# A change to a kernel

A Trainium2 kernel in raw Bass. Each change is traced through the code before it is run; then its result is given, and at the end why.

## The inputs

From the reference program:

~~~python
D_MODEL = 1024
BATCH = 1
SEQ = 1024
DEPTH = 1
DEC_BATCH = 8
DEC_SEQ = 4
PAST_LEN = 1024
PAGE_SIZE = 128
HEAD_DIM = 64
NSA_HEADS = 8
FOX_HEADS = 8
MIX_WIDTH = (NSA_HEADS + FOX_HEADS) * HEAD_DIM
NSA_KV_HEADS = 2
NSA_GROUP = NSA_HEADS // NSA_KV_HEADS
CMP_BLOCK = 32
CMP_STRIDE = 16
CMP_HIDDEN = 2 * HEAD_DIM
SLC_BLOCK = 64
N_SELECT = 16
WINDOW = 512
T5_BUCKETS = 32
T5_EXACT = T5_BUCKETS // 2
T5_MAX_DIST = 128
D_FF = -(-8 * D_MODEL // (3 * 256)) * 256
Q_BLOCK = 128
NORM_EPS = 1e-6
NEG_INF = -1e30
FORCE_SCORE = 1e4
FORGET_BIAS_INIT = 3.0
IN_SIZES = (NSA_HEADS * HEAD_DIM,) + (NSA_KV_HEADS * HEAD_DIM,) * 6 + (3 * NSA_HEADS,) + (FOX_HEADS * HEAD_DIM,) * 3 + (FOX_HEADS,)
IN_COLS = sum(IN_SIZES)
kernel_name = 'nsa_fox_hybrid_step'
_drawn_inputs = setup_inputs
def setup_inputs(seed: int = 0) -> dict:
    key = jax.random.key(seed)
    ks = jax.random.split(key, 32)
    def nrm(k, shape, scale=1.0):
        return scale * jax.random.normal(k, shape, jnp.float32)
    def gain(k, shape):
        return 1.0 + nrm(k, shape, 0.05)
    n_pages = PAST_LEN // PAGE_SIZE
    n_pool = (5 * DEC_BATCH * n_pages) // 4
    n_win = min(WINDOW, PAST_LEN)
    page_table = jax.random.permutation(ks[6], n_pool)[: DEC_BATCH * n_pages].reshape(DEC_BATCH, n_pages).astype(jnp.int32)
    return {
        'x_prompt': nrm(ks[0], (BATCH, SEQ, D_MODEL)),
        'x_sample': nrm(ks[1], (DEC_BATCH, DEC_SEQ, D_MODEL)),
        'cache_nsa_kv': nrm(ks[2], (DEPTH, n_pool, PAGE_SIZE, 4, NSA_KV_HEADS, HEAD_DIM)),
        'cache_fox_kv': nrm(ks[3], (DEPTH, n_pool, PAGE_SIZE, 2, FOX_HEADS, HEAD_DIM)),
        'cache_fox_logf': jax.nn.log_sigmoid(FORGET_BIAS_INIT + nrm(ks[4], (DEPTH, n_pool, PAGE_SIZE, FOX_HEADS))),
        'state_win_kv': nrm(ks[5], (DEPTH, DEC_BATCH, n_win, 2, NSA_KV_HEADS, HEAD_DIM)),
        'page_table': page_table,
        'rel_bias': nrm(ks[7], (T5_BUCKETS, NSA_HEADS), 0.5),
        'norm_mix_pre': gain(ks[8], (DEPTH, D_MODEL)),
        'norm_mix_post': gain(ks[9], (DEPTH, D_MODEL)),
        'norm_ffn_pre': gain(ks[10], (DEPTH, D_MODEL)),
        'norm_ffn_post': gain(ks[11], (DEPTH, D_MODEL)),
        'w_in': nrm(ks[12], (DEPTH, D_MODEL, IN_COLS), D_MODEL ** -0.5),
        'b_gate': nrm(ks[13], (DEPTH, 3, NSA_HEADS), 0.1),
        'b_forget': FORGET_BIAS_INIT + nrm(ks[14], (DEPTH, FOX_HEADS), 0.5),
        'cmp_pe': nrm(ks[15], (DEPTH, 2, CMP_BLOCK, HEAD_DIM), 0.1),
        'cmp_w1': nrm(ks[16], (DEPTH, 2, CMP_BLOCK * HEAD_DIM, CMP_HIDDEN), (CMP_BLOCK * HEAD_DIM) ** -0.5),
        'cmp_w2': nrm(ks[17], (DEPTH, 2, CMP_HIDDEN, HEAD_DIM), CMP_HIDDEN ** -0.5),
        'grp_norm_nsa': gain(ks[18], (DEPTH, NSA_HEADS * HEAD_DIM)),
        'grp_norm_fox': gain(ks[19], (DEPTH, FOX_HEADS * HEAD_DIM)),
        'w_o': nrm(ks[20], (DEPTH, MIX_WIDTH, D_MODEL), MIX_WIDTH ** -0.5),
        'w_ffn_gate': nrm(ks[21], (DEPTH, D_MODEL, D_FF), D_MODEL ** -0.5),
        'w_ffn_up': nrm(ks[22], (DEPTH, D_MODEL, D_FF), D_MODEL ** -0.5),
        'w_ffn_down': nrm(ks[23], (DEPTH, D_FF, D_MODEL), D_FF ** -0.5),
    }
def setup_inputs(seed=0):
    import zlib
    import numpy as np
    out = dict(_drawn_inputs(seed))
    spreads = {}
    factors = {}
    for name, (base, spread) in spreads.items():
        noise = np.random.default_rng([zlib.crc32(name.encode()), seed]).standard_normal(out[name].shape)
        drawn = base * np.exp(spread * noise) if base else spread * noise
        out[name] = jnp.asarray(drawn.astype(out[name].dtype))
    for name, factor in factors.items():
        out[name] = (out[name] * factor).astype(out[name].dtype)
    return out
~~~

## The kernel

This version passes the check below. Parts that the changes do not touch are left out, as marked.

~~~python
import numpy as np
import concourse.bass as bass
from concourse import mybir
from contextlib import ExitStack
F32 = mybir.dt.float32
F32R = mybir.dt.float32r
I32 = mybir.dt.int32
ACT = mybir.ActivationFunctionType
ALU = mybir.AluOpType
AX = mybir.AxisListType
P = 128
D = 1024
KD = D // P
T = 1024
QT = T // P
NS, TS = 8, 4
S = NS * TS
N = T + S
NB = N // 3
DH = 64
H = 8
G, R = 2, 4
PAST = 1024
PAGE = 128
PAGES = PAST // PAGE
WIN = 512
DFF = 2816
FT = DFF // P
CB, CS = 32, 16
NC = PAST // CS - 1
# ... lines 31 to 37 left out
    def __init__(self, sem, names, rounds=1):
        self.sem, self.names, self.per = sem, list(names), len(names)
# ... lines 40 to 48 left out
    def wait(self, eng, name, i=0, back=0):
        if back and not self.slack:
            return
        eng.wait_ge(self.sem, self.at(name, i, back))
# ... lines 53 to 65 left out
        l.update(n0=n, t0=t, stored0=list(stored))
# ... lines 67 to 73 left out
PLAN, NZ, NTURN, NAT_STORED = projection_plan()
TILE = {l["name"]: l["n0"] for l in PLAN}
def program(nc, a, o, c):
# ... lines 77 to 79 left out
    with root:
        def sb(ctx, name, shape, dt=F32):
            return ctx.enter_context(nc.sbuf_tensor(name, shape, dt))
        def sem(name):
            return root.enter_context(nc.semaphore(name))
        psum = root.enter_context(nc.psum_tensor("psum", [P, 8, 512], F32))
        bank = [psum[:, i, :] for i in range(8)]
        zT = nc.dram_tensor("zT", (NZ, P, N), F32).ap()
        vw_nat = nc.dram_tensor("vw_nat", (T, P), F32).ap()
        negck = nc.dram_tensor("negck", (H, T), F32).ap()
        gfT = nc.dram_tensor("gfT", (GF, N), F32).ap()
        bias_tab = nc.dram_tensor("bias_tab", (H, P, 384), F32).ap()
        gates_dram = nc.dram_tensor("gates_dram", (3, NS, H * TS), F32).ap()
        kc_dram = nc.dram_tensor("kc_dram", (G * DH, NC), F32).ap()
        vc_dram = nc.dram_tensor("vc_dram", (NC, G * DH), F32).ap()
        x_dram = nc.dram_tensor("x_dram", (P, KD, N), F32).ap()
        x1_dram = nc.dram_tensor("x1_dram", (P, KD, N), F32).ap()
        oT_dram = nc.dram_tensor("oT_dram", (2 * H * DH, N), F32).ap()
        ident = sb(root, "ident", [P, P])
        ones = sb(root, "ones", [P, P])
        gains = sb(root, "gains", [P, 6, KD])
        eps = sb(root, "eps", [P, 1])
        gf_nat = sb(root, "gf_nat", [P, QT + 1, GF])
# ... lines 103 to 108 stand in the diff
        build_a(nc, a, o, c, env)
        build_b(nc, a, o, c, env)
        with ExitStack() as ffn:
            with ExitStack() as later:
# ... lines 113 to 123 left out
def product(nc, dst, w_hi, w_lo, x_hi, x_lo, start, stop):
    nc.tensor.matmul(dst, w_hi, x_hi, start=start, stop=False)
    nc.tensor.matmul(dst, w_hi, x_lo, start=False, stop=False)
    return nc.tensor.matmul(dst, w_lo, x_hi, start=False, stop=stop)
TURN_BANKS = (0, 1, 2, 6, 7)
EARLY = KD * N + 2 * 2 * PAGES * 2 * P
def early_tiles(nc, ctx):
    w1 = ctx.enter_context(nc.sbuf_tensor("w1", [P, 2, CB, P], F32))
    ctx.enter_context(nc.sbuf_tensor("w1_rest", [P, KD * N - 2 * CB * P], F32))
    return w1, ctx.enter_context(nc.sbuf_tensor("chunks", [P, 2, 2, PAGES, 2 * P], F32))
def page_of(eng, pages, s, p):
    return eng.value_load(pages[0:1, s * PAGES + p:s * PAGES + p + 1], min_val=0, max_val=POOL_PAGES - 1)
def load_sequence(eng, a, pages, chunks, s, done):
    for p in range(PAGES):
        src = a["cache_nsa_kv"][0, bass.ds(page_of(eng, pages, s, p), 1)].rearrange("o p a g d -> (o p) (a g d)")[:, 0:2 * P]
        eng.dma_start(chunks[:, s // 2 % 2, s % 2, p, :], src).then_inc(done, 16)
def build_a(nc, a, o, c, env):
    (y_prompt, y_sample, nsa_kv_prompt, fox_kv_prompt, logf_prompt, win_kv_prompt,
     nsa_kv_sample, fox_kv_sample, logf_sample, win_kv_sample) = o
    ident, ones, gains, gf_nat, bank = (env[k] for k in ("ident", "ones", "gains", "gf_nat", "bank"))
    eps, pages, w1, chunks = (env[k] for k in ("eps", "pages", "w1", "chunks"))
    pages_loaded, w1_loaded, chunk_loaded = (env[k] for k in ("pages_loaded", "w1_loaded", "chunk_loaded"))
    x_dram, zT, vw_nat, negck, gfT = (env[k] for k in ("x_dram", "zT", "vw_nat", "negck", "gfT"))
    sem = env["sem"]
    ctx = ExitStack()
    with ctx:
        def sb(name, shape, dt=F32):
            return ctx.enter_context(nc.sbuf_tensor(name, shape, dt))
        xT = sb("xT", [P, KD, N])
        with ExitStack() as first:
            x_nat = first.enter_context(nc.sbuf_tensor("x_nat", [P, QT, D], F32))
            xs_nat = first.enter_context(nc.sbuf_tensor("xs_nat", [S, D], F32))
# ... lines 156 to 169 left out
        x_hi = sb("x_hi", [P, KD, N], F32R)
        x_lo = sb("x_lo", [P, KD, N], F32R)
# ... lines 172 to 174 left out
        w_hi = sb("w_hi", [P, 2, KD, P], F32R)
        w_lo = sb("w_lo", [P, 2, KD, P], F32R)
# ... lines 177 to 180 left out
        ones_set = sem("ones_set")
# ... lines 182 to 187 left out
        w_split = sem("w_split")
        gf_split = sem("gf_split")
        z_done = sem("z_done")
        z_copied = sem("z_copied")
# ... lines 192 to 222 left out
                def pair(i):
                    for s in range(2):
                        n = i * 2 + (l["n0"] + s)
                        sp.wait_ge(z_copied, n + 3)
                        sp.dma_start(zT[bass.ds(n, 1)].rearrange("o p n -> p (o n)"), z_stage[:, s, :]).then_inc(zt_stored[s], 16)
                    if not l["turn"]:
                        return
                    for s in range(2):
                        m = i * 2 + (l["t0"] + s)
                        sp.wait_ge(turn_copied, m * 3 + 5)
                        done = nat_stored[s]
                        if l["name"] == "win_kv":
                            kv = s
                            sp.dma_start(win_kv_prompt[0, 0].rearrange("(t p) a g d -> p t a (g d)", p=P)[:, :, kv],
                                           nat[:, s, QT // 2:QT, :]).then_inc(done, 16)
                            sp.dma_start(win_kv_sample[0, :, WIN - TS:WIN, kv].rearrange("s t g d -> s t (g d)"),
                                           nat[0:S, s, QT, :]).then_inc(done, 16)
                            if s == 1:
                                sp.dma_start(vw_nat.rearrange("(t p) d -> p t d", p=P), nat[:, s, 0:QT, :]).then_inc(done, 16)
                        else:
                            op, os = (nsa_kv_prompt, nsa_kv_sample) if l["name"] == "nsa_kv" else (fox_kv_prompt, fox_kv_sample)
                            cols = bass.ds(i * 256 + s * P, P)
                            sp.dma_start(op[0, 0].rearrange("(t p) a g d -> p t (a g d)", p=P)[:, :, cols],
                                           nat[:, s, 0:QT, :]).then_inc(done, 16)
                            sp.dma_start(os[0].rearrange("s t a g d -> (s t) (a g d)")[:, cols],
                                           nat[0:S, s, QT, :]).then_inc(done, 16)
# ... lines 249 to 276 left out
                def pair(i):
                    for s in range(2):
                        n = i * 2 + (l["n0"] + s)
                        pool.wait_ge(w_split, n + 1)
                        pool.dma_start(w_ring[:, s], W[:, :, bass.ds(i * 256 + (l["col"] + s * P), P)]).then_inc(w_loaded[s], 16)
# ... lines 282 to 287 left out
        def _(pe):
            pe.sem_inc(z_done, 2)
            pe.wait_ge(ident_loaded, 16)
            def turn_x(t):
                rows = P if t < QT else S
                pe.wait_ge(x_loaded[t // 2], 32 if t < QT else 16)
                for b in range(2):
                    j = 2 * t + b
                    if j >= 5:
                        pe.wait_ge(x_low, j - 4)
                        pe.wait_ge(x_raw, (j - 5) // 2 + 1)
                    for q in range(4):
                        k = 4 * b + q
                        src = x_nat[:, t, k * P:(k + 1) * P] if t < QT else xs_nat[:, k * P:(k + 1) * P]
                        last = nc.tensor.transpose(bank[TURN_BANKS[j % 5]][:, q * P:q * P + rows], src, ident[0:rows, 0:rows])
                    last.then_inc(xt_turned, 1)
            def gates(b):
                tok = slice(b * NB, (b + 1) * NB)
                pe.wait_ge(gf_split, 3)
                pe.wait_ge(x_low, 2 * (((b + 1) * NB - 1) // P) + 2)
# ... lines 308 to 311 left out
            def spread_rstd():
                pe.wait_ge(ones_set, 5)
                pe.wait_ge(inverted, 2)
                pe.wait_ge(x_raw, QT + 1)
                pe.wait_ge(x_low, 2 * QT + 2)
                for t in range(QT + 1):
                    n = P if t < QT else S
                    if t == QT:
                        pe.wait_ge(rstd_ready, 1)
# ... lines 321 to 348 stand in the diff
                        n = i * 2 + (l["n0"] + s)
                        m = i * 2 + (l["t0"] + s)
                        pe.wait_ge(z_copied, n + 3)
                        for part in range(3):
                            pe.wait_ge(turn_copied, m * 3 + (part + 1))
                            for q in range(4 if part < 2 else 1):
                                t = 4 * part + q
                                cols = P if part < 2 else S
                                dst = bank[6 + (part if s == 0 else 1 - part) % 2]
# ... lines 358 to 364 stand in the diff
                    pe.wait_ge(rstd_ready, 3)
                    for t in range(QT + 1):
                        n = P if t < QT else S
# ... lines 368 to 372 left out
        def _(act):
            def tile_of(j):
                t, b = divmod(j, 2)
                rows = P if t < QT else S
# ... lines 377 to 379 left out
            for t in range(QT + 1):
                rows = P if t < QT else S
                for b in range(2):
                    src, ks, tok = tile_of(2 * t + b)
# ... lines 384 to 392 stand in the diff
            act.wait_ge(squared, QT + 1)
            nc.scalar.activation(total[:, :], total[:, :], ACT.Sqrt, bias=eps[:, 0:1], scale=1.0 / D).then_inc(rooted, 1)
            for part in range(3):
                act.wait_ge(spread, part + 1)
                n = 4 * P if part < 2 else S
                nc.scalar.copy(rstd[:, part * 4 * P:part * 4 * P + n], bank[6 + part % 2][:, 0:n]).then_inc(rstd_ready, 1)
# ... lines 399 to 407 left out
            act.sem_inc(turn_copied, 2)
            for l in PLAN:
                if l["name"] == "q_f":
                    act.wait_ge(gf_stored, 80)
                    for kv in range(2):
                        for half in range(2):
                            act.dma_start(w1[half * DH:(half + 1) * DH, kv], a["cmp_w1"][0, kv].rearrange("(t d) n -> d t n", d=DH)).then_inc(w1_loaded, 16)
# ... lines 415 to 419 left out
                def pair(i):
                    for s in range(2):
                        m = i * 2 + (l["t0"] + s)
                        act.wait_ge(nat_stored[s], i * l["per"][s] + l["stored0"][s])
                        for part in range(3):
                            act.wait_ge(turned, m * 3 + (part + 1))
                            src = bank[6 + (part if s == 0 else 1 - part) % 2]
                            if part < 2:
                                nc.scalar.copy(nat[:, s, 4 * part:4 * part + 4, :],
                                               src[:, :].rearrange("p (q n) -> p q n", q=4)).then_inc(turn_copied, 1)
                            else:
                                nc.scalar.copy(nat[0:S, s, QT, :], src[0:S, 0:P]).then_inc(turn_copied, 1)
                loop(act, l["pairs"], pair)
# ... lines 433 to 438 stand in the diff
                ks, tok = slice(4 * b, 4 * b + 4), slice(t * P, t * P + rows)
                src = bank[TURN_BANKS[j % 5]].rearrange("p (q n) -> p q n", q=4)[:, :, 0:rows]
# ... lines 441 to 446 left out
                nc.vector.tensor_tensor(x_lo[:, ks, tok], src, x_hi[:, ks, tok].bitcast(F32), ALU.subtract).then_inc(x_low, 1)
            def split(n, s, load):
                dve.wait_ge(w_loaded[s], load)
                dve.wait_ge(z_done, n + 1)
                nc.vector.tensor_tensor(w_ring[:, s], w_ring[:, s], by_k.to_broadcast([P, KD, P]), ALU.mult).then_inc(w_high, 1)
                dve.wait_ge(w_high, n * 2 + 1)
                nc.vector.tensor_copy(w_hi[:, s], w_ring[:, s]).then_inc(w_high, 1)
                dve.wait_ge(w_high, n * 2 + 2)
                nc.vector.tensor_tensor(w_lo[:, s], w_ring[:, s], w_hi[:, s].bitcast(F32), ALU.subtract).then_inc(w_split, 1)
# ... lines 456 to 463 left out
            dve.wait_ge(gf_split, 2)
# ... lines 465 to 471 stand in the diff
                low(j)
# ... lines 473 to 480 left out
            for b in range(3):
                tok = slice(b * NB, (b + 1) * NB)
                nc.vector.tensor_tensor(gfz[:, tok], bank[3 + b][0:GF, 0:NB], rstd[0:GF, tok], ALU.mult).then_inc(gf_dve, 1)
            dve.wait_ge(gf_dve, 3)
            dve.sem_inc(z_copied, 1)
            dve.wait_ge(gf_act, 1)
            nc.vector.tensor_scalar(lf_min[:, :], gfz[0:H, :], 0.0, None, ALU.min).then_inc(gf_dve, 1)
# ... lines 488 to 491 left out
            nc.vector.tensor_tensor(gfz[0:H, :], lf_min[:, :], lf_abs[:, :], ALU.subtract).then_inc(gf_dve, 1)
# ... lines 493 to 495 left out
            for l in PLAN:
                scale = SCALE if l["name"] in ("q_n", "q_f") else 1.0
                def pair(i, ahead=True):
                    for s in range(2):
                        n = i * 2 + (l["n0"] + s)
                        dve.wait_ge(z_done, n + 3)
                        dve.wait_ge(zt_stored[s], i * 16 + 16 * (l["n0"] // 2 + 1))
                        for b in range(3):
                            tok = slice(b * NB, (b + 1) * NB)
                            last = nc.vector.scalar_tensor_tensor(out=z_stage[:, s, tok], in0=bank[3 * s + b][:, 0:NB], scalar=scale, in1=rstd[:, tok],
                                                                  op0=ALU.mult, op1=ALU.mult)
                        last.then_inc(z_copied, 1)
                        if ahead:
                            split(n + 2, s, i * 16 + 16 * (l["n0"] // 2 + 2))
# ... lines 510 to 518 left out
def loop(eng, count, body):
    if count == 1:
        body(0)
        return
    with eng.Fori(0, count) as i:
        body(i)
SEQ4 = 4
RN = NS // SEQ4
NEW = SEQ4 * TS
L = PAST + TS
LN = PAST + NEW
# ... lines 530 to 569 left out
        self.bank, self.before = {}, {}
# ... lines 571 to 641 left out
FILLS = [(kind, r, n) for r in range(RN) for kind in "KV" for n in range(PAGES)]
def build_b(nc, a, o, c, env):
    (y_prompt, y_sample, nsa_kv_prompt, fox_kv_prompt, logf_prompt, win_kv_prompt,
     nsa_kv_sample, fox_kv_sample, logf_sample, win_kv_sample) = o
    ident, psum, sem, pages, w1, chunks = (env[k] for k in ("ident", "psum", "sem", "pages", "w1", "chunks"))
    pages_loaded, w1_loaded, chunk_loaded = (env[k] for k in ("pages_loaded", "w1_loaded", "chunk_loaded"))
    zT, gfT, oT_dram, bias_tab, kc_dram, vc_dram, gates_dram = (env[k] for k in ("zT", "gfT", "oT_dram", "bias_tab", "kc_dram", "vc_dram", "gates_dram"))
    ctx = ExitStack()
    with ctx:
        def sb(name, shape, dt=F32, where=None):
            return (where or ctx).enter_context(nc.sbuf_tensor(name, shape, dt))
        with ExitStack() as early:
# ... lines 654 to 677 stand in the diff
        lfT = sb("lfT", [32, L])
        ck = sb("ck", [32, L])
        q_nsa = sb("sq_nsa", [P, NS, 32])
        q_fox = sb("sq_fox", [P, NS, 160])
# ... lines 682 to 690 stand in the diff
        bias_s = sb("bias_s", [P, P + TS])
        bias_c = sb("bias_c", [P, NC])
        mask_new = sb("mask_new", [P, TS + 2 * NEW])
        bias_new = sb("bias_new", [P, NEW])
        overlap = sb("overlap", [NC, 16])
# ... lines 696 to 703 stand in the diff
        DVE = Steps(sem("b_dve"), dve_steps())
        ENG = {"A": ACTS, "V": DVE}
        rel_loaded, tab_done, tab_copied, tab_stored = sem("b_rel_loaded"), sem("b_tab_done"), sem("b_tab_copied"), sem("b_tab_stored")
        w2_loaded, cleared = sem("b_w2_loaded"), sem("b_cleared")
        setup_loaded, bias_c_set = sem("b_setup_loaded"), sem("b_bias_c_set")
        nsa_loaded = [sem(f"b_nsa_loaded{n}") for n in range(2)]
        lf_loaded, win_loaded, new_loaded, v_new_loaded = sem("b_lf_loaded"), sem("b_win_loaded"), sem("b_new_loaded"), sem("b_v_new_loaded")
        ring_loaded = [sem(f"b_ring_loaded{n}") for n in range(SLOTS)]
        so_stored = sem("b_so_stored")
        def ring_wait(eng, kind, r, n):
            f = FILLS.index((kind, r, n))
            eng.wait_ge(ring_loaded[f % SLOTS], 64 * (f // SLOTS + 1))
            return f % SLOTS
        with nc.Block() as block:
            @block.sync
            def _(sp):
                def load_chunks(c):
                    if c >= 2:
                        PE.wait(sp, ("ct", c - 2, 1, 3))
                    if c == 4:
                        sp.dma_start(chunks[:, 0, 0], nsa_kv_prompt[0, 0].rearrange("(t p) a g d -> p t (a g d)", p=P)[:, :, 0:2 * P]).then_inc(chunk_loaded[0], 16)
                        return
                    for b in range(2):
                        load_sequence(sp, a, pages, chunks, 2 * c + b, chunk_loaded[c % 2])
                def load_lf(r):
                    for p in range(PAGES):
                        for q in range(SEQ4):
                            page = page_of(sp, pages, r * SEQ4 + q, p)
                            sp.dma_start(lf_rows[:, r, p, q, :], a["cache_fox_logf"][0, bass.ds(page, 1)].rearrange("o p h -> (o p) h")).then_inc(lf_loaded, 16)
                def fill(f):
                    which, r, p = FILLS[f]
                    if f >= SLOTS:
                        kind, r0, p0 = FILLS[f - SLOTS]
                        PE.wait(sp, ("kf", r0, p0, SEQ4 - 1) if kind == "K" else ("use_v", r0, p0))
                    at = 0 if which == "K" else 512
                    for q in range(SEQ4):
                        page = page_of(sp, pages, r * SEQ4 + q, p)
                        src = a["cache_fox_kv"][0, bass.ds(page, 1)].rearrange("o p a h d -> (o p) (a h d)")
# ... lines 742 to 753 stand in the diff
                    if r:
                        PE.wait(pool, ("o_nsa", r - 1))
                    for q in range(SEQ4):
                        pool.dma_start(win_rows[:, :, q, :], a["state_win_kv"][0, r * SEQ4 + q].rearrange("(t p) a g d -> p t (a g d)", p=P)).then_inc(win_loaded, 16)
                    for p in range(PAGES):
                        for q in range(SEQ4):
                            page = page_of(pool, pages, r * SEQ4 + q, p)
                            pool.dma_start(nsa_page[:, p, q, :], a["cache_nsa_kv"][0, bass.ds(page, 1)].rearrange("o p a g d -> (o p) (a g d)")[:, 2 * P:4 * P]).then_inc(nsa_loaded[p // 4], 16)
# ... lines 762 to 765 left out
                pool.memset(q_nsa[:, :, :], 0.0).then_inc(cleared, 1)
# ... lines 767 to 772 left out
                with nc.allow_non_contiguous_dma(reason="position embeddings as columns, gates and heads of the sampled tokens"):
                    for kv in range(2):
                        pool.dma_start(pe_cols[:, kv, :], a["cmp_pe"][0, kv].rearrange("t d -> d t")).then_inc(w2_loaded, 16)
# ... lines 776 to 828 left out
                pool.wait_ge(so_stored, 16 * (2 + 4 * H))
            @block.tensor
            def _(pe):
# ... lines 832 to 840 left out
                def position_bias():
                    pe.wait_ge(rel_loaded, 32)
                    pe.wait_ge(cleared, 4)
                    nc.tensor.matmul(psum[0:H, 7, 0:384], rel[:, :], onehot[:, :], start=True, stop=True).then_inc(tab_done, 1)
                    pe.wait_ge(tab_copied, 1)
                    pe.wait_ge(w1_loaded, 64)
# ... lines 847 to 857 stand in the diff
                    for t, count in tiles:
                        pe.wait_ge(chunk_loaded[t % 2], CT_LOADED[t])
                        for kv in range(2):
# ... lines 861 to 869 left out
                    for back in (2, 1):
                        wait_ev(("ct", tiles[-1][0], 1, 2 * tiles[-1][1] - back))
                    for kv in range(2):
                        dst = [bank_of(("hid", st, kv, g)) for g in range(G)]
                        for t in range(CB):
                            first = t // CS
                            for g in range(G):
                                part = slice(g * DH, (g + 1) * DH)
# ... lines 878 to 935 left out
                def nsa_values(r):
# ... lines 937 to 940 left out
                    pe.wait_ge(v_new_loaded, 16 * V_NEW_LOADS)
# ... lines 942 to 945 left out
                    for n in range(4):
                        for q in range(SEQ4):
                            nc.tensor.matmul(dst[rows_of(q), 0:P], ptT[:, r, PT["win"] + n, rows_of(q)], win_rows[:, n, q, P:2 * P], start=False, stop=False)
                    for q in range(SEQ4):
                        nc.tensor.matmul(dst[rows_of(q), 0:P], ptT[0:NC, r, PT["cmp"], rows_of(q)], vc[:, r * SEQ4 + q, :], start=False, stop=False)
                    nc.tensor.matmul(dst[:, 0:P], ptT[0:NEW, r, PT["win"] + 4, :], v_new[:, r, P:2 * P], start=False, stop=False)
                    last = nc.tensor.matmul(dst[:, 0:P], ptT[0:NEW, r, PT["slc"] + 8, :], v_new[:, r, 0:P], start=False, stop=True)
                    PE.done(last, job)
                def keys(r):
                    pe.wait_ge(lf_loaded, 512 * (r + 1))
                    for half in range(2):
                        job = ("lf", r, half)
                        dst = bank_of(job)
                        for k in range(4):
                            last = nc.tensor.transpose(dst[0:32, k * P:(k + 1) * P], lf_rows[:, r, 4 * half + k].rearrange("p q h -> p (q h)"), ident[:, :])
                        PE.done(last, job)
                    job = ("s_cmp", r)
# ... lines 963 to 968 left out
                    pe.wait_ge(win_loaded, 64 * (r + 1))
# ... lines 970 to 1104 left out
            def _(act):
                def turn_done(job):
                    _, r, _ = job
                    PE.wait(act, job)
                    src = psum[:, B.bank[job], :]
# ... lines 1110 to 1121 left out
                for st in range(2):
                    for job, engine, _ in compress_jobs():
                        if engine == "A" and job[0] == "ct" and CT_TILES[job[1]][0] == st:
                            evict_ct(act, nc.scalar.copy, ACTS, job)
                    for kv in range(2):
# ... lines 1127 to 1133 stand in the diff
                            ACTS.done(nc.scalar.activation(hidden[:, kv, g, 0:n], psum[:, B.bank[job], 0:n], ACT.Gelu_apprx_tanh, bias=pe_bias[:, kv:kv + 1]), ("ev", job))
                for r in range(RN):
                    evict_keys(act, nc.scalar.copy, ACTS, ("kw", r, 0))
                    exponent("cmp", r, s_cmp, 0)
# ... lines 1138 to 1162 left out
            def _(dve):
# ... lines 1164 to 1178 left out
                for st in range(2):
                    for job, engine, _ in compress_jobs():
                        if engine == "V" and job[0] == "ct" and CT_TILES[job[1]][0] == st:
                            evict_ct(dve, nc.vector.tensor_copy, DVE, job)
                            if job[1:] == (0, 1, 3):
# ... lines 1184 to 1191 stand in the diff
                    for s in SETS[st]:
                        DVE.done(nc.vector.tensor_copy(vc[:, s, :], bank(("vc", s))[0:NC, 0:P]), ("ev", ("vc", s)))
                dve.wait_ge(setup_loaded, 16 * SETUP_LOADS)
                dve.wait_ge(new_loaded, 16 * NEW_LOADS)
# ... lines 1196 to 1237 left out
                    DVE.done(nc.vector.tensor_copy(s_slc[:, 0:512], psum[:, B.bank["s_slc", r, 0], :]), ("ev", ("s_slc", r, 0)))
# ... lines 1239 to 1253 left out
                    DVE.done(nc.vector.tensor_reduce(stat[:, 13:14], choice[:, 1, 0:14], AX.X, ALU.max), ("last", r))
# ... lines 1255 to 1269 left out
                            DVE.done(nc.vector.tensor_copy(s_fox[:, 0:512], psum[:, B.bank["s_fox", r, 0], :]), ("ev", ("s_fox", r, 0)))
                        if n == 5:
                            DVE.done(nc.vector.tensor_copy(o_nsa[:, :], bank(("o_nsa", r))[:, 0:P]), ("ev", ("o_nsa", r)))
# ... lines 1273 to 1276 left out
                    DVE.done(nc.vector.tensor_copy(s_fox[:, 512:1024], psum[:, B.bank["s_fox", r, 1], :]), ("ev", ("s_fox", r, 1)))
# ... lines 1278 to 1290 left out
    for hp in range(PAIRS):
# ... lines 1292 to 1316 left out
    for u, (hp, m, kind, e) in enumerate(UNITS):
# ... lines 1318 to 1327 left out
    hp, m = divmod(macro, QT)
# ... lines 1329 to 1335 left out
    for hp, m, kind, e in UNITS:
# ... lines 1337 to 1370 left out
def pool_order():
    names = [("table", 0), ("table", 1), ("mask", 0, 0), ("mask", 0, 1)]
    for macro in range(MACROS):
        hp, m = divmod(macro, QT)
        if macro + 1 < MACROS:
            names += [("mask", macro + 1, e) for e in range(2)]
        if m == 2 and hp + 1 < PAIRS:
# ... lines 1378 to 1383 stand in the diff
    return dict(q_fox=sb("q_fox", [P, 2, 2, T]), k_fox=sb("k_fox", [P, 2, 2, T]), v_fox=sb("v_fox", [P, 2, 2, QT, DH]),
                decay=sb("decay", [P, 2, 2, T]), bias=sb("bias", [P, H, 2 * P]), causal=sb("causal", [P, P]), band=sb("band", [P, P]))
def build_c(nc, a, o, c, env, mixT, low):
    (y_prompt, y_sample, nsa_kv_prompt, fox_kv_prompt, logf_prompt, win_kv_prompt,
     nsa_kv_sample, fox_kv_sample, logf_sample, win_kv_sample) = o
    ident, gf_nat, psum = (env[k] for k in ("ident", "gf_nat", "psum"))
# ... lines 1390 to 1395 stand in the diff
        def sb(name, shape, dt=F32):
# ... lines 1397 to 1414 stand in the diff
        neg_max_c = sb("neg_max_c", [P, 2, 8])
        denom = sb("denom", [P, 2, 6])
        denom_c = sb("denom_c", [P, 2, 2, 8])
        factor = sb("factor", [P, 2, 8])
        slots = [psum[:, 2 * b:2 * b + 2, :].rearrange("p b n -> p (b n)") for b in range(2)]
# ... lines 1420 to 1427 stand in the diff
        turned, copied = sem("c_turned"), {"A": sem("c_copied_act"), "V": sem("c_copied_dve")}
        summed, weighed_set = sem("c_summed"), sem("c_weighed_set")
# ... lines 1430 to 1450 left out
        with nc.Block() as block:
            @block.sync
            def _(sp):
# ... lines 1454 to 1464 stand in the diff
                        sp.dma_start(decay[:, hp % 2, e, :], negck[h:h + 1, :].to_broadcast([P, T])).then_inc(fox_loaded[hp % 2], 16)
                        for half in range(2):
                            part = slice(half * DH, (half + 1) * DH)
                            sp.dma_start(q_fox[part, hp % 2, e, :], rows[h * DH + TILE["q_f"] * P:(h + 1) * DH + TILE["q_f"] * P, 0:T]).then_inc(fox_loaded[hp % 2], 16)
                            sp.dma_start(k_fox[part, hp % 2, e, :], rows[h * DH + TILE["fox_kv"] * P:(h + 1) * DH + TILE["fox_kv"] * P, 0:T]).then_inc(fox_loaded[hp % 2], 16)
                        sp.dma_start(v_fox[:, hp % 2, e], fox_kv_prompt[0, 0, :, 1, h, :].rearrange("(t p) d -> p t d", p=P)).then_inc(fox_loaded[hp % 2], 16)
                for half in range(2):
# ... lines 1472 to 1491 stand in the diff
            def _(pe):
                pe.wait_ge(filled, 2)
                def scores(u):
# ... lines 1495 to 1498 left out
                    if kind == "cmp":
                        if e == 0:
                            pe.wait_ge(q_loaded[hp % 2], 64 * (hp // 2 + 1) + (64 if hp % 2 == 0 else 0))
                        for j in range(4):
                            for par in range(2):
                                i = QT - 1 - 2 * j - par
                                part = slice(par * DH, (par + 1) * DH)
# ... lines 1506 to 1519 left out
                    for half in range(2):
                        part = slice(half * DH, (half + 1) * DH)
# ... lines 1522 to 1775 left out
    def __init__(self, env, prefix, n, banks, sums=True):
        s = env["sem"]
        self.nc, self.env, self.n, self.banks = env["nc"], env, n, banks
# ... lines 1779 to 1782 left out
    def act(self, act, src, ready, sq, rstd, free=None):
# ... lines 1784 to 1817 left out
            last = nc.tensor.matmul(self.env["psum"][:, self.banks + b, 0:NB], self.env["ones"][:, :], ssum[:, b * NB:(b + 1) * NB],
                                    start=True, stop=True)
        last.then_inc(self.total, 1)
def build_d(nc, a, env, xT, m_hi, m_lo):
    x_dram, x1_dram, gains, psum, sem = (env[k] for k in ("x_dram", "x1_dram", "gains", "psum", "sem"))
    ctx = ExitStack()
    with ctx:
        def sb(name, shape, dt=F32):
            return ctx.enter_context(nc.sbuf_tensor(name, shape, dt))
# ... lines 1827 to 1832 left out
        w_hi = sb("d_w_hi", [P, 2, KD, P], F32R)
        w_lo = sb("d_w_lo", [P, 2, KD, P], F32R)
# ... lines 1835 to 1837 left out
        w_high, w_split = sem("d_w_high"), sem("d_w_split")
# ... lines 1839 to 1975 left out
    x1_dram, gains, psum, sem, ident = (env[k] for k in ("x1_dram", "gains", "psum", "sem", "ident"))
    y_prompt, y_sample = o[0], o[1]
    ctx = ExitStack()
    with ctx:
        def sb(name, shape, dt=F32):
            return ctx.enter_context(nc.sbuf_tensor(name, shape, dt))
# ... lines 1982 to 2034 left out
def build_e(nc, a, env, hf_hi, hf_lo, yT):
    psum, sem = env["psum"], env["sem"]
    ctx = ExitStack()
    with ctx:
        hT = ctx.enter_context(nc.sbuf_tensor("hT", [P, FT, N], F32))
        with ExitStack() as one:
            def sb(name, shape, dt=F32):
                return one.enter_context(nc.sbuf_tensor(name, shape, dt))
# ... lines 2043 to 2108 left out
        with ExitStack() as two:
            def sb(name, shape, dt=F32):
                return two.enter_context(nc.sbuf_tensor(name, shape, dt))
            FG = 2
# ... lines 2113 to 2239 left out
~~~

## The check

Each version is built for the chip and then run in the instruction-level simulator with its race detector on. The run must end, and the outputs must be finite and agree with the reference within bounds. A version can fail by a data race, a semaphore race, a deadlock, NaN or inf, wrong values, a read of memory that it has not written, or a refusal by the build. The simulator fills memory that was never written with NaN and refuses most reads of bytes that still belong to an earlier tile. The race detector takes semaphore waits and drains, with what follows from them, as order. Queue order serves between TensorE's matmuls and transposes, except in the row-tile case below; on another engine it does not order a compute instruction's write after an earlier compute instruction's read, whatever the distance. It also counts as data races, when nothing orders them, two engines on one PSUM bank and 32-partition quadrant, reads included; two matmuls from different row tiles of one tiling mode into one bank and quadrant; and two Pool instructions in which different Q7 cores both read or both write the same 16 partitions, the cores being counted from each operand's start partition. A wait on an engine's compute instruction covers its earlier compute instructions. Most reads of SBUF or PSUM bytes last written under another tensor's name are refused, padding included.

## Change 1, to the kernel above

~~~diff
--- before.py
+++ after.py
@@ -103,6 +103,10 @@
         pages = sb(root, "pages", [1, NS * PAGES], I32)
         with ExitStack() as early:
             w1, chunks = early_tiles(nc, early)
+        with ExitStack() as early:
+            q_nsa, k_slc, k_win, v_slc, v_win = query_tiles(nc, early)
+        q_loaded = [sem(f"c_q_loaded{hp}") for hp in range(2)]
+        kv_loaded = sem("c_kv_loaded")
         pages_loaded, w1_loaded = sem("pages_loaded"), sem("w1_loaded")
         chunk_loaded = [sem(f"chunk_loaded{n}") for n in range(2)]
         env = dict(locals())
@@ -321,28 +325,27 @@
                     last = nc.tensor.matmul(bank[6 + t // 4 % 2][:, t % 4 * P:t % 4 * P + n], ones[0:n, :], diag[0:n, t, 0:n], start=True, stop=True)
                     if t % 4 == 3 or t == QT:
                         last.then_inc(spread, 1)
-            for t in range(4):
+            for t in range(5):
                 turn_x(t)
             gates(0)
-            for t in range(4, 7):
+            for t in range(5, QT + 1):
                 turn_x(t)
             gates(1)
-            for t in range(7, QT + 1):
-                turn_x(t)
             gates(2)
-            spread_rstd()
             for l in PLAN:
+                def project(i, s):
+                    n = i * 2 + (l["n0"] + s)
+                    pe.wait_ge(w_split, n + 3)
+                    pe.wait_ge(z_copied, n + 1)
+                    for b in range(3):
+                        for k in range(KD):
+                            tok = slice(b * NB, (b + 1) * NB)
+                            last = product(nc, bank[3 * s + b][:, 0:NB], w_hi[:, s, k, :], w_lo[:, s, k, :],
+                                           x_hi[:, k, tok], x_lo[:, k, tok], k == 0, k == KD - 1)
+                    last.then_inc(z_done, 1)
                 def pair(i):
                     for s in range(2):
-                        n = i * 2 + (l["n0"] + s)
-                        pe.wait_ge(w_split, n + 3)
-                        pe.wait_ge(z_copied, n + 1)
-                        for b in range(3):
-                            for k in range(KD):
-                                tok = slice(b * NB, (b + 1) * NB)
-                                last = product(nc, bank[3 * s + b][:, 0:NB], w_hi[:, s, k, :], w_lo[:, s, k, :],
-                                               x_hi[:, k, tok], x_lo[:, k, tok], k == 0, k == KD - 1)
-                        last.then_inc(z_done, 1)
+                        project(i, s)
                     if not l["turn"]:
                         return
                     for s in range(2):
@@ -358,7 +361,13 @@
                                 last = nc.tensor.transpose(dst[0:cols, q * P:(q + 1) * P],
                                                            z_stage[:, s, t * P:t * P + cols], ident[:, :])
                             last.then_inc(turned, 1)
-                loop(pe, l["pairs"], pair)
+                if l is PLAN[0]:
+                    project(0, 0)
+                    spread_rstd()
+                    project(0, 1)
+                    pair(1)
+                else:
+                    loop(pe, l["pairs"], pair)
                 if l is PLAN[0]:
                     pe.wait_ge(gf_act, 4)
                     pe.wait_ge(gf_dve, 8)
@@ -384,9 +393,10 @@
                     nc.scalar.copy(x_hi[:, ks, tok], src).then_inc(x_high, 1)
                     if b == 0:
                         nc.scalar.copy(xT[:, ks, tok], src).then_inc(x_raw, 1)
-                if t == 0:
-                    act.wait_ge(ones_set, 5)
-                else:
+            act.wait_ge(ones_set, 5)
+            for t in range(QT + 1):
+                rows = P if t < QT else S
+                if t:
                     act.wait_ge(squared, t)
                 nc.scalar.activation(square[0:rows, :], x_nat[:, t, :] if t < QT else xs_nat[:, :], ACT.Square,
                                      accum_out=total[0:rows, t:t + 1]).then_inc(squared, 1)
@@ -433,6 +443,7 @@
         @block.vector
         def _(dve):
             by_k = gains[:, 0, :].unsqueeze(2)
+            dve.sem_inc(w_split, 2)
             def low(j):
                 t, b = divmod(j, 2)
                 rows = P if t < QT else S
@@ -465,7 +476,6 @@
             nc.vector.tensor_tensor(w_gf_lo[:, :, :], w_gf[:, :, :], w_gf_hi[:, :, :].bitcast(F32), ALU.subtract).then_inc(gf_split, 1)
             for j in range(4, 14):
                 low(j)
-            dve.sem_inc(w_split, 2)
             dve.sem_inc(z_copied, 1)
             split(0, 0, 16)
             for j in range(14, 2 * QT + 2):
@@ -654,24 +664,30 @@
             sb("early_space", [P, EARLY], where=early)
             chunksT = sb("chunksT", [P, 2, CS, 5, DH], where=early)
             hidden = sb("hidden", [P, 2, G, 5 * NC], where=early)
+        kT_fox = sb("kT_fox", [P, 12, 512])
+        s_win, s_slc = sb("s_win", [P, WIN + NEW]), sb("s_slc", [P, LN])
+        s_cmp = sb("s_cmp", [P, NC])
+        p_imp = sb("p_imp", [P, NC])
+        impT = sb("impT", [NC, P])
+        o_nsa = sb("so_nsa", [P, P])
+        o_nsaT = sb("so_nsaT", [P, P])
+        sb("w1_after", [P, KD * N - 12 * 512 - WIN - NEW - LN - 2 * 64 - 3 * P])
         fox_ring = sb("fox_ring", [P, SLOTS, SEQ4, 512])
-        kT_fox = sb("kT_fox", [P, 12, 512])
         ptT = sb("ptT", [P, RN, 24, P])
-        s_win, s_slc, s_fox = sb("s_win", [P, WIN + NEW]), sb("s_slc", [P, LN]), sb("s_fox", [P, LN])
+        s_fox = sb("s_fox", [P, LN])
         o_fox = sb("so_fox", [P, 512])
         o_foxT = sb("so_foxT", [P, 512])
+        nsa_page = sb("nsa_page", [P, PAGES, SEQ4, 2 * P])
+        win_rows = sb("win_rows", [P, WIN // P, SEQ4, 2 * P])
         w2k = sb("w2k", [P, 3 * DH])
         w2v = sb("w2v", [P, DH])
         pe_cols = sb("pe_cols", [DH, 2, CB])
-        pe_row = sb("pe_row", [1, 2 * P])
         pe_bias = sb("pe_bias", [P, 2])
         rel = sb("rel", [33, H])
         onehot = sb("onehot", [33, 384])
         bias_vec = sb("bias_vec", [H, 384])
         kc = sb("kc", [P, 9 * NC])
         vc = sb("vc", [NC, 9, P])
-        nsa_page = sb("nsa_page", [P, PAGES, SEQ4, 2 * P])
-        win_rows = sb("win_rows", [P, WIN // P, SEQ4, 2 * P])
         lf_rows = sb("lf_rows", [P, RN, PAGES, SEQ4, H])
         kT_nsa = sb("kT_nsa", [P, 3, 512])
         lf_new = sb("lf_new", [32, RN, TS])
@@ -682,9 +698,6 @@
         k_new = sb("k_new", [P, 6, S])
         v_new = sb("v_new", [NEW, RN, 2 * P + 512])
         gates = sb("gates", [P, RN, 3])
-        s_cmp = sb("s_cmp", [P, NC])
-        p_imp = sb("p_imp", [P, NC])
-        impT = sb("impT", [NC, P])
         stat = sb("stat", [P, 16])
         choice = sb("choice", [P, 4, 16])
         iota = sb("iota", [P, 16])
@@ -696,8 +709,6 @@
         group_sum = sb("group_sum", [P, P])
         neg_pick = sb("neg_pick", [32, SEQ4, 32])
         imp_rows = sb("imp_rows", [P, 16])
-        o_nsa = sb("so_nsa", [P, P])
-        o_nsaT = sb("so_nsaT", [P, P])
         B = Banks(B_JOBS)
         PE = Steps(sem("b_pe"), pe_steps())
         ACTS = Steps(sem("b_act"), act_steps())
@@ -742,12 +753,18 @@
                         sp.dma_start(fox_ring[:, f % SLOTS, q, :], src[:, at:at + 512]).then_inc(ring_loaded[f % SLOTS], 16)
                 for chunk_tile in (2, 3, 4):
                     load_chunks(chunk_tile)
-                    if chunk_tile > 2:
-                        load_lf(chunk_tile - 3)
+                load_lf(0)
+                PE.wait(sp, ("ct", 4, 1, 1))
+                for f in range(4):
+                    fill(f)
+                load_lf(1)
                 PE.wait(sp, ("vc", 8))
                 DVE.wait(sp, ("ev", ("vc", 8)))
-                for f in range(len(FILLS)):
+                for f in range(4, len(FILLS)):
                     fill(f)
+                PE.wait(sp, ("o_nsa", RN - 1))
+                load_queries(sp, env, 0)
+                load_shared(sp, env, nsa_kv_prompt)
             @block.gpsimd
             def _(pool):
                 def load_nsa(r):
@@ -847,11 +864,7 @@
                     pe.wait_ge(w2_loaded, 64)
                     for kv in range(2):
                         for t in range(CB):
-                            last = nc.tensor.matmul(psum[0:1, 7, kv * P:(kv + 1) * P], pe_cols[:, kv, t:t + 1], w1[0:DH, kv, t, :], start=(t == 0), stop=(t == CB - 1))
-                    last.then_inc(tab_done, 1)
-                    pe.wait_ge(tab_copied, 2)
-                    for kv in range(2):
-                        last = nc.tensor.transpose(psum[:, 7, kv:kv + 1], pe_row[0:1, kv * P:(kv + 1) * P], ident[0:1, 0:1])
+                            last = nc.tensor.matmul(psum[:, 7, kv:kv + 1], w1[0:DH, kv, t, :], pe_cols[:, kv, t:t + 1], start=(t == 0), stop=(t == CB - 1))
                     last.then_inc(tab_done, 1)
                 def compress(st):
                     tiles = [(t, count) for t, (of, _, count) in enumerate(CT_TILES) if of == st]
@@ -1127,7 +1140,7 @@
                         for g in range(G):
                             job = ("hid", st, kv, g)
                             n = len(SETS[st]) * NC
-                            act.wait_ge(tab_copied, 3)
+                            act.wait_ge(tab_copied, 2)
                             PE.wait(act, job)
                             if st:
                                 PE.wait(act, ("vc", 3))
@@ -1184,8 +1197,6 @@
                                 dve.wait_ge(tab_done, 1)
                                 nc.vector.tensor_copy(bias_vec[:, :], psum[0:H, 7, 0:384]).then_inc(tab_copied, 1)
                                 dve.wait_ge(tab_done, 2)
-                                nc.vector.tensor_copy(pe_row[:, :], psum[0:1, 7, 0:2 * P]).then_inc(tab_copied, 1)
-                                dve.wait_ge(tab_done, 3)
                                 nc.vector.tensor_copy(pe_bias[:, :], psum[:, 7, 0:2]).then_inc(tab_copied, 1)
                     n, first = len(SETS[st]) * NC, SETS[st][0] * NC
                     DVE.done(nc.vector.tensor_copy(kc[:, first:first + n], bank(("kc", st))[:, 0:n]), ("ev", ("kc", st)))
@@ -1378,6 +1389,29 @@
             names += [("table", 2 * hp + 2 + e) for e in range(2)]
         names += [("factor", macro), ("sum", macro, 0), ("sum", macro, 1)]
     return names
+C_FIRST = H * 120 + 2 * 2 * 4 * DH + 2 * 2 * 4 * P
+C_QUERY = 2 * 2 * T + 2 * G * T + 2 * G * QT * DH
+def query_tiles(nc, ctx):
+    def sb(name, shape):
+        return ctx.enter_context(nc.sbuf_tensor(name, shape, F32))
+    sb("behind_mix", [P, 3 * KD * N + C_FIRST])
+    return sb("q_nsa", [P, 2, 2, T]), sb("k_slc", [P, G, T]), sb("k_win", [P, G, T]), sb("v_slc", [P, G, QT, DH]), sb("v_win", [P, G, QT, DH])
+def load_queries(sp, env, hp):
+    rows = env["zT"].rearrange("n p t -> (n p) t")
+    for e in range(2):
+        src = rows[(2 * hp + e) * DH + TILE["q_n"] * P:(2 * hp + e + 1) * DH + TILE["q_n"] * P, 0:T]
+        for half in range(2):
+            sp.dma_start(env["q_nsa"][half * DH:(half + 1) * DH, hp % 2, e, :], src).then_inc(env["q_loaded"][hp % 2], 16)
+def load_shared(sp, env, nsa_kv_prompt):
+    rows = env["zT"].rearrange("n p t -> (n p) t")
+    done = env["kv_loaded"]
+    for half in range(2):
+        part = slice(half * DH, (half + 1) * DH)
+        sp.dma_start(env["k_slc"][part, :, :], rows[(TILE["nsa_kv"] + 2) * P:(TILE["nsa_kv"] + 3) * P, 0:T].rearrange("(g d) t -> d g t", g=G)).then_inc(done, 16)
+        sp.dma_start(env["k_win"][part, :, :], rows[TILE["win_kv"] * P:(TILE["win_kv"] + 1) * P, 0:T].rearrange("(g d) t -> d g t", g=G)).then_inc(done, 16)
+    for g in range(G):
+        sp.dma_start(env["v_slc"][:, g], nsa_kv_prompt[0, 0, :, 3, g, :].rearrange("(t p) d -> p t d", p=P)).then_inc(done, 16)
+        sp.dma_start(env["v_win"][:, g], env["vw_nat"].rearrange("(t p) (g d) -> p t g d", p=P, g=G)[:, :, g, :]).then_inc(done, 16)
 def low_tiles(nc, ctx):
     def sb(name, shape, dt=F32):
         return ctx.enter_context(nc.sbuf_tensor(name, shape, dt))
@@ -1390,6 +1424,7 @@
     zT, vw_nat, negck, oT_dram, bias_tab, kc_dram, vc_dram = (env[k] for k in ("zT", "vw_nat", "negck", "oT_dram", "bias_tab", "kc_dram", "vc_dram"))
     sem = env["sem"]
     rows = zT.rearrange("n p t -> (n p) t")
+    q_nsa, k_slc, k_win, v_slc, v_win, q_loaded, kv_loaded = (env[k] for k in ("q_nsa", "k_slc", "k_win", "v_slc", "v_win", "q_loaded", "kv_loaded"))
     q_fox, k_fox, v_fox, decay, bias, causal, band = (low[k] for k in ("q_fox", "k_fox", "v_fox", "decay", "bias", "causal", "band"))
     ctx = ExitStack()
     with ctx:
@@ -1397,18 +1432,14 @@
             return ctx.enter_context(nc.sbuf_tensor(name, shape, dt))
         bias_cmp = sb("bias_cmp", [P, H, 120])
         bias_cx = sb("bias_cx", [P, 2, 2, 4, DH])
-        q_nsa = sb("q_nsa", [P, 2, 2, T])
-        k_slc = sb("k_slc", [P, G, T])
-        k_win = sb("k_win", [P, G, T])
+        outT = sb("outT", [P, 2, 4, P])
+        weighed = sb("weighed", [P, 2, 4, P])
+        sb("c_query", [P, C_QUERY])
         k_cmp = sb("k_cmp", [P, G, DH])
-        v_slc = sb("v_slc", [P, G, QT, DH])
-        v_win = sb("v_win", [P, G, QT, DH])
         v_cmp = sb("v_cmp", [P, 2, G * DH])
         probs = sb("probs", [P, 4, T])
         probsT = sb("probsT", [P, 4, T])
         cmpT = sb("cmpT", [P, 2, 2, 512])
-        outT = sb("outT", [P, 2, 4, P])
-        weighed = sb("weighed", [P, 2, 4, P])
         o_sum = sb("o_sum", [P, 2, P])
         parts = sb("parts", [P, 4, 4])
         neg_max = sb("neg_max", [P, 4])
@@ -1420,8 +1451,6 @@
         ring = [psum[:, 4 + b, :] for b in range(3)]
         outs = psum[:, 7, :]
         tables_loaded, filled = sem("c_tables_loaded"), sem("c_filled")
-        kv_loaded = sem("c_kv_loaded")
-        q_loaded = [sem(f"c_q_loaded{hp}") for hp in range(2)]
         fox_loaded = [sem(f"c_fox_loaded{hp}") for hp in range(2)]
         sampled_loaded = sem("c_sampled_loaded")
         scored, part_done, max_done, exp_done = sem("c_scored"), sem("c_part_done"), sem("c_max_done"), sem("c_exp_done")
@@ -1454,11 +1483,6 @@
                 flat = bias_tab.rearrange("h q x -> h (q x)")[:, 127:127 + P * 383].rearrange("h (q x) -> q h x", x=383)
                 sp.dma_start(bias[:, :, :], flat[:, :, 0:2 * P]).then_inc(tables_loaded, 16)
                 sp.wait_ge(filled, 2)
-                def load_q(hp):
-                    for e in range(2):
-                        src = rows[(2 * hp + e) * DH + TILE["q_n"] * P:(2 * hp + e + 1) * DH + TILE["q_n"] * P, 0:T]
-                        for half in range(2):
-                            sp.dma_start(q_nsa[half * DH:(half + 1) * DH, hp % 2, e, :], src).then_inc(q_loaded[hp % 2], 16)
                 def load_fox(hp):
                     for e in range(2):
                         h = 2 * hp + e
@@ -1472,20 +1496,12 @@
                     part = slice(half * DH, (half + 1) * DH)
                     sp.dma_start(k_cmp[part, :, 0:NC], kc_dram.rearrange("(g d) n -> d g n", g=G)).then_inc(q_loaded[0], 16)
                     sp.dma_start(v_cmp[half * DH:half * DH + NC, half, :], vc_dram).then_inc(q_loaded[0], 16)
-                load_q(0)
-                for half in range(2):
-                    part = slice(half * DH, (half + 1) * DH)
-                    sp.dma_start(k_slc[part, :, :], rows[(TILE["nsa_kv"] + 2) * P:(TILE["nsa_kv"] + 3) * P, 0:T].rearrange("(g d) t -> d g t", g=G)).then_inc(kv_loaded, 16)
-                    sp.dma_start(k_win[part, :, :], rows[TILE["win_kv"] * P:(TILE["win_kv"] + 1) * P, 0:T].rearrange("(g d) t -> d g t", g=G)).then_inc(kv_loaded, 16)
                 load_fox(0)
-                for g in range(G):
-                    sp.dma_start(v_slc[:, g], nsa_kv_prompt[0, 0, :, 3, g, :].rearrange("(t p) d -> p t d", p=P)).then_inc(kv_loaded, 16)
-                    sp.dma_start(v_win[:, g], vw_nat.rearrange("(t p) (g d) -> p t g d", p=P, g=G)[:, :, g, :]).then_inc(kv_loaded, 16)
                 sp.dma_start(mixT[:, :, T:N], oT_dram.rearrange("(k p) n -> p k n", p=P)[:, :, T:N]).then_inc(sampled_loaded, 16)
                 for hp in range(1, PAIRS):
                     if hp >= 2:
                         sp.wait_ge(summed, summed_through(last_pair((hp - 1) * QT - 1)))
-                    load_q(hp)
+                    load_queries(sp, env, hp)
                     load_fox(hp)
                 sp.wait_ge(sampled_loaded, 16)
             @block.tensor
~~~

### Trace

1. Hunks in order.
   - `program`: adds `query_tiles`, and moves `q_loaded` and `kv_loaded` to root.
   - PE of A: `turn_x` regrouped 0..4, 5..8; `project(0, 0)` (banks 0-2) runs before `spread_rstd` (banks 6, 7).
   - ACT of A: squares follow all copies.
   - DVE of A: `dve.sem_inc(w_split, 2)` moves to the start.
   - B tiles: `kT_fox`, scores and `o_nsa` go over `w1`; `nsa_page` and `win_rows` move down; `pe_row` goes.
   - B sync: four early fills, `load_lf` reordered, `load_queries` and `load_shared` at the end.
   - B `pe_bias`: direct matmul into bank 7, with one `tab_done` and one `tab_copied` fewer.
   - C: helpers added, `c_query` reserves space, `load_q` and the shared loads removed.

2. Turn order in A. Do PE and DVE wait on each other? `turn_x(4)` is j=8, 9, needing `x_low` 4 and 5 and `x_raw` 2 and 3. Low 4 needs only an earlier turn plus the `gf_split` work, which no printed line ties to a gate matmul. `gates(0)` needs `x_low` 2*(351//128)+2 = 6, and j=5 is already turned. j=17 needs `x_low` 13, which `range(4, 14)` reaches before the split. `gates(1)` needs 12 and `gates(2)` needs 18; low 14..17 follow `split(0, 0)`, whose `z_done` wait of 1 is met by `pe.sem_inc(z_done, 2)`. No cycle.

3. `project(0, 0)` overwrites banks 0, 1, 2, last used by j=15, 16, 17. It no longer follows `pe.wait_ge(x_raw, QT + 1)`. Can it overtake ACT's `xT` copy of j=16 from bank 1? PE has passed `gates(2)`, so `x_low` is 18. Low 17 subtracts `x_hi` of j=17, which ACT writes after the j=16 copy of `xT`. The wait inside `low` lies in omitted lines, but the subtraction needs that `x_high`; a wait on an engine's compute instruction covers its earlier compute ones, so the copy is covered. All `x_hi` and `x_lo` tokens are ready by the same wait.

4. Semaphores of that project: `w_split >= 3` is the initial 2 plus `split(0, 0)`; `z_copied >= 1` is the DVE increment before that split. Neither needs rstd. Next comes `spread_rstd` with all its waits, then `project(0, 1)` needing `z_copied >= 2`. That increment follows the gfz products, which need rstd; spread is already issued, so it arrives. Banks 3-5 of the gates are protected by it. The trip order n=0, 1, 2, 3 equals two pairs. This relies on `PLAN[0]` having two pairs and no turn: the plan is omitted, but 512 columns of `q_n` are four tiles, and PE, DVE and sync would otherwise disagree in count.

5. Squares. `act.wait_ge(squared, t)` still orders the reused `square`, and `rows` is recomputed. Each x_nat tile is loaded, since ACT's earlier copies followed PE turns that waited for `x_loaded`. PE needs no square before `turn_x(8)`, so the later squares block nothing.

6. `w_split` early: Pool's waits of 1 and 2 open at once, so `w_ring[0]` and `w_ring[1]` load sooner. Is anything older there? `w_ring`'s allocation is omitted; the printed readers all wait for `w_loaded`. Reuse n=2 needs `w_split >= 3`, still the real split. Closed as far as printed.

7. B addresses, in floats from the common base. `w1` plus rest is 8448, chunks 8192 to 16640, `chunksT` 10240 to 26880, `hidden` 1260 to 28140. New: 6144+528+1040+64+64+128+128+128 = 8224, and `w1_after` is 224, giving 8448 exactly with 63 padded to 64. `fox_ring` slots are 2048 each: slots 0-3 cover 8448..16640, exactly chunks. SLOTS is omitted; 6 gives `ptT` 20736..26880, ending exactly where `chunksT` does, then `s_fox`, `o_fox`, `o_foxT` to 28944, `nsa_page` to 37136 and `win_rows` to 41232. Pool's early loads into the last two lie above 28140, clear of the early tiles.

8. Are the early fills safe? `PE.wait(sp, ("ct", 4, 1, 1))` names the last job of the one-sequence tile, matching `2 * tiles[-1][1] - back` = 1. PE's earlier ct transposes, the readers of chunks, are covered. Slots 4 and up still wait for `("vc", 8)` on PE and DVE. Tile 4 is loaded before this wait, so no deadlock. `load_lf(0)` gives 32*16 = 512, as `keys(0)` asks; `load_lf(1)` comes later than before and no earlier wait needs it.

9. Does `kT_fox` or `s_cmp` overwrite `w1` while hid matmuls read it? ACT's and DVE's r loops stand after both st loops. ACT's last `PE.wait(act, job)` is hid of st 1, and DVE's is vc of st 1, later on PE. The score and key tiles are evictions of PE jobs after those. Closed.

10. `pe_bias`: `w1[0:DH, kv, t, :]` is 64x128 stationary, `pe_cols` 64x1 moving, output 128x1 fp32 in PSUM: legal. The kv=1 group opens after kv=0 closed in bank 7. The Trainium skill's PSUM page says a first matmul clears the bits of the bank, not its data, so column 0 survives. Counts: `tab_done` 1 and 2, `tab_copied` 1 and 2; ACT waits for 2, and DVE's copy waits for `tab_done` 2. Omitted lines could hold another wait of 3; none is printed.

11. Query tiles. `behind_mix` is 25344+4032 = 29376; the tiles take 4096+2048+2048+1024+1024 = 10240, to 39616. In B this lies inside `nsa_page` and `win_rows` (28944..41232). `("o_nsa", RN - 1)` is set by the last matmul of `nsa_values(1)`, which reads `win_rows`; key transposes and slc products precede it, and the row loads were awaited by PE. Nothing after SP's wait reads those tiles. `lf_rows` and the rest lie above 41232.

12. In C, `bias_cmp` 960 + `bias_cx` 1024 + `outT` 1024 + `weighed` 1024 = 4032 = C_FIRST, and `c_query` equals C_QUERY. Alignment rests on mixT plus two KD*N tiles standing before; `low_tiles` sums to 16640, under 16896, but the lines placing it are omitted. The 3*KD*N matches `mixT`, `m_hi`, `m_lo`. Reads use the handles the DMAs wrote, so the owner name agrees.

13. Counts in C: `q_loaded[0]` gets 64 in B plus 64 from `k_cmp` and `v_cmp` = 128, as the hp=0 wait asks; hp=2 reaches 192. `kv_loaded` still gets 8*16. The reload for hp >= 2 keeps its `summed` wait. DMAs still in flight at B's end are awaited by those semaphores. The DRAM sources `zT`, `vw_nat` and `nsa_kv_prompt` are A's outputs; their closing waits are in omitted lines, and the new reads come late in B.

14. Space in B: +224 for `w1_after`, -256 for `pe_row`; C keeps its total. No growth.

15. The riskiest access is the query DMA over `nsa_page`, closed by `PE.wait(sp, ("o_nsa", RN - 1))`; next is bank 1 in `project(0, 0)`, closed by `x_low` 18. Residual doubt sits in omitted placement lines. The forecast is a pass.

Verdict before the run: it passes the check (chance of passing: 80 in 100).

### Result

The version failed with a semaphore race.

~~~text
SemaphoreRace: SP (I-3843) increments semaphore 158:b_lf_loaded from 512 to 528 and is not ordered after PE (I-7761)'s wait for it >= 512, which can be met by SP (I-3170) (incremented it to 16), SP (I-3184) (incremented it to 32), SP (I-3198) (incremented it to 48), SP (I-3212) (incremented it to 64), SP (I-3226) (incremented it to 80), SP (I-3240) (incremented it to 96), SP (I-3254) (incremented it to 112), SP (I-3268) (incremented it to 128), SP (I-3282) (incremented it to 144), SP (I-3296) (incremented it to 160), SP (I-3310) (incremented it to 176), SP (I-3324) (incremented it to 192), SP (I-3338) (incremented it to 208), SP (I-3352) (incremented it to 224), SP (I-3366) (incremented it to 240), SP (I-3380) (incremented it to 256), SP (I-3394) (incremented it to 272), SP (I-3408) (incremented it to 288), SP (I-3422) (incremented it to 304), SP (I-3436) (incremented it to 320), SP (I-3
~~~

## Trying a fix

The message sets SP's I-3843, which raises b_lf_loaded from 512 to 528, against PE's I-7761, a wait for at least 512; its list of SP increments, from I-3170, is cut. `load_lf(0)` issues 8 * 4 = 32 DMAs, 32 * 16 = 512, and `keys(0)` waits for 512. So I-3843 is the first DMA of `load_lf(1)`. The change put `PE.wait(sp, ("ct", 4, 1, 1))` and four fills before it; these order it after neither that later PE wait nor the completions it counts. The repair can order round 1 after either. A wait of SP for 512 before `load_lf(1)` supplies the second, without holding SP until `keys(0)`. The moved `q_loaded` reloads keep their `summed` wait, and `ring_loaded` reuse keeps its PE wait.

~~~diff
--- before.py
+++ after.py
@@ -758,4 +758,5 @@
                 for f in range(4):
                     fill(f)
+                sp.wait_ge(lf_loaded, 512)
                 load_lf(1)
                 PE.wait(sp, ("vc", 8))
~~~

Every increment of round 1 now follows all 32 completions of round 0, which are the ones PE's wait for 512 counts. The new wait needs only DMAs already issued by SP, so it cannot deadlock, and no count or space changes. The remaining risk is a second fault that this race hid, in the moved B tiles or the early query loads, where placement rests on left-out lines. A pass is more likely than not. Chance of passing: 82 in 100.

The patched version passed the check.

The run confirms that `sp.wait_ge(lf_loaded, 512)` clears the race and that no second fault stood behind it in the simulator; the patched version was not run on a chip. It cures the fault: round 1 starts only after all of round 0's loads. It gives up the overlap of the two rounds' loads, and SP's later fills also stand behind the new wait. That the loads formerly landed before PE's wait remains a guess.

## Why change 1 failed

The deciding rule: an increment that a wait did not count is safe when it is ordered after the wait, or after the increments that the wait counted. Issue order on SP's queue gives neither, since the loads of both rounds may be in flight together.

A chip can be harmed. The Trainium skill's DMA page says that, when two DMAs in flight share a semaphore, a wait can pass before the earlier one has landed. Round 1's counts could so stand in for a missing load of round 0, and PE would transpose stale `lf_rows`.

The trace in hindsight. Step 8 went wrong. It moved on from the reordered loads with "`load_lf(1)` comes later than before and no earlier wait needs it". It counted that 512 is reached, but not that round 1 could also supply part of it.

The printed code showed this: `.then_inc(lf_loaded, 16)` serves both rounds, and the SP waits printed before `load_lf(1)` name only `ct` jobs, and `kf` or `use_v` jobs for fills from `SLOTS` on. The waits on `("vc", 8)` come after those loads. Being later was no safeguard, and may have brought round 1's increments nearer the wait.

Step 13 recounted `q_loaded` and `kv_loaded` and passed over `lf_loaded`, whose increments the change shifted. The forecast of a pass in step 15 and in the verdict rested on this gap and was false. The sums recount correctly: 224 floats for `w1_after`, 4032 for `C_FIRST`, 29376 for `behind_mix`.

To carry over. When a change moves a DMA batch that shares a counting semaphore with an earlier batch, check that the later batch's increments are ordered after each wait for the earlier total, or after all the increments that this wait counts; otherwise add such a wait or give each batch its own semaphore.
